# A change to a kernel

A Trainium2 kernel in raw Bass. Each change is traced through the code before it is run; then its result is given, and at the end why.

## The inputs

From the reference program:

~~~python
D_MODEL = 1024
BATCH = 1
SEQ = 128
DEPTH = 1
DEC_BATCH = 1
DEC_SEQ = 2048
PAST_LEN = 256
GRID_W = 64
CHUNK = 128
D_A = 1024
H_A = 4
DH_A = D_A // H_A
D_B = 1024
G_B = 4
DG_B = D_B // G_B
N_IF = 2 * 2 * H_A
N_IN = 5 * D_A + N_IF + 3 * D_B + 2 * D_MODEL
EPS = 1e-6
kernel_name = "hybrid_mlstm_gmlp_diffusion_step"
_drawn_inputs = setup_inputs
def setup_inputs(seed: int = 0) -> dict:
    key = jax.random.key(seed)
    ks = jax.random.split(key, 20)
    nrm = lambda k, shape, s: jax.random.normal(k, shape, jnp.float32) * s
    f_bias = jnp.linspace(3.0, 6.0, H_A, dtype=jnp.float32)
    b_if = jnp.stack([nrm(ks[9], (DEPTH, 2, H_A), 0.1),
                      f_bias + nrm(ks[10], (DEPTH, 2, H_A), 0.1)], axis=2)
    return {
        "x_prompt": nrm(ks[0], (BATCH, SEQ, D_MODEL), 1.0),
        "x_sample": nrm(ks[1], (DEC_BATCH, DEC_SEQ, D_MODEL), 1.0),
        "c": nrm(ks[2], (DEC_BATCH, D_MODEL), 1.0),
        "state_C": nrm(ks[3], (DEC_BATCH, DEPTH, 2, H_A, DH_A, DH_A), 0.5),
        "state_n": nrm(ks[4], (DEC_BATCH, DEPTH, 2, H_A, DH_A), 0.5),
        "state_m": nrm(ks[5], (DEC_BATCH, DEPTH, 2, H_A), 1.0),
        "c_ctx": nrm(ks[6], (D_MODEL,), 1.0),
        "norm_g": 1.0 + nrm(ks[7], (DEPTH, D_MODEL), 0.02),
        "w_ada": nrm(ks[8], (DEPTH, D_MODEL, 3 * D_MODEL), 0.5 * D_MODEL ** -0.5),
        "b_ada": nrm(ks[11], (DEPTH, 3 * D_MODEL), 0.02),
        "w_in": nrm(ks[12], (DEPTH, D_MODEL, N_IN), D_MODEL ** -0.5),
        "b_if": b_if,
        "g_sgu": 1.0 + nrm(ks[13], (DEPTH, D_B), 0.02),
        "w_s": nrm(ks[14], (DEPTH, G_B, CHUNK, CHUNK), CHUNK ** -0.5),
        "b_s": 1.0 + nrm(ks[15], (DEPTH, G_B, CHUNK), 0.1),
        "w_proj_a": nrm(ks[16], (DEPTH, D_A, D_MODEL), D_A ** -0.5),
        "w_proj_b": nrm(ks[17], (DEPTH, D_B, D_MODEL), D_B ** -0.5),
        "w_out": nrm(ks[18], (DEPTH, D_MODEL, D_MODEL), D_MODEL ** -0.5),
        "norm_f": 1.0 + nrm(ks[19], (D_MODEL,), 0.02),
    }
def setup_inputs(seed=0):
    import zlib
    import numpy as np
    out = dict(_drawn_inputs(seed))
    spreads = {}
    factors = {'state_C': 8.0,
     'state_n': 4.378,
     'state_m': 6.591,
     'g_sgu': 8.0,
     'b_s': 4.942,
     'norm_f': 2.84}
    for name, (base, spread) in spreads.items():
        noise = np.random.default_rng([zlib.crc32(name.encode()), seed]).standard_normal(out[name].shape)
        drawn = base * np.exp(spread * noise) if base else spread * noise
        out[name] = __import__('jax').numpy.asarray(drawn.astype(out[name].dtype))
    for name, factor in factors.items():
        out[name] = (out[name] * factor).astype(out[name].dtype)
    return out
~~~

## The kernel

This version passes the check below. Parts that the changes do not touch are left out, as marked.

~~~python
from contextlib import ExitStack
import concourse.bass as bass
from concourse import mybir
F32 = mybir.dt.float32
F32R = mybir.dt.float32r
ALU = mybir.AluOpType
ACT = mybir.ActivationFunctionType
P = 128
D = 1024
KT = D // P
H = 4
DH = D // H
HT = DH // P
N_IF = 2 * 2 * H
CTX = 1
LAT = 16
NC = CTX + LAT
# ... lines 18 to 22 left out
DE = DH + 1
# ... lines 24 to 26 left out
def wait(eng, sem, value):
    if not (isinstance(value, int) and value <= 0):
        eng.wait_ge(sem, value)
passed = []
def wait_alone(eng, sem, value):
    if not isinstance(value, int):
        eng.wait_ge(sem, value)
        eng.sem_inc(passed[-1], 1)
    elif value > 0:
        eng.wait_ge(sem, value)
def build(nc, x_prompt, x_sample, c, state_C, state_n, state_m, c_ctx, norm_g, w_ada, b_ada, w_in, b_if,
# ... lines 38 to 41 left out
    def sem(name, software_dma=False):
        if software_dma:
            return top.enter_context(nc.semaphore(name))
        made = nc.semaphore(name)
        held.append((made, made.__enter__()))
        return held[-1][1]
# ... lines 48 to 50 left out
            def _(pool):
                for _, s in held:
                    pool.sem_clear(s)
        while held:
            held.pop()[0].__exit__(None, None, None)
    def sb(stack, name, shape, dt=F32):
        return stack.enter_context(nc.sbuf_tensor(name, shape, dt))
    def ps(stack, name, shape):
        return stack.enter_context(nc.psum_tensor(name, shape, F32))
    def dram(name, shape):
        return nc.dram_tensor(name, shape, F32, kind="Internal").ap()
    w_in2 = w_in[0]
    qT_d, kT_d, gateA_d, u_d, sga_d, sgb_d, m_d = (
        dram(n, [KT, P, TOK]) for n in
        ("qT_d", "kT_d", "gateA_d", "u_d", "sga_d", "sgb_d", "m_d"))
    v_d = dram("v_d", [TOK, D])
# ... lines 67 to 69 left out
    r_d = dram("r_d", [2 * H, TOK])
    sp_d = dram("sp_d", [2 * H, NC])
    gate_d = dram("gate_d", [2, D])
    with top:
        passed.append(top.enter_context(nc.semaphore("passed")))
        ident = sb(top, "ident", [P, P])
        mask = sb(top, "mask", [P, 2, P])
        modT = sb(top, "modT", [P, 3 * KT, 2])
        modA = sb(top, "modA", [P, KT, 2])
        with ExitStack() as st:
# ... lines 80 to 95 left out
            GRP = 4
# ... lines 97 to 132 left out
                def _(act):
                    act.wait_ge(c_loaded, 64)
                    nc.scalar.activation(csig[:, :, :], cT[:, :, :], ACT.Sigmoid).then_inc(sig_done, 1)
# ... lines 136 to 172 left out
        cols = sb(top, "cols", [P, NC, 6 * H])
        spb = sb(top, "spb", [P, 2 * H, NC])
# ... lines 175 to 177 left out
            ysp = sb(st, "ysp", [P, 2, KT, TOK], F32R)
# ... lines 179 to 199 left out
    hi_done = [sem(f"n_hi_done{s}") for s in range(2)]
    lo_done = [sem(f"n_lo_done{s}") for s in range(2)]
    with ExitStack() as st:
        xt = sb(st, "n_xt", [P, 2, D])
# ... lines 204 to 214 left out
            def _(sp):
                def step(s, n, c, stream, t0):
                    wait_alone(sp, turned[s], n)
                    src = x_prompt[0] if c is None else x_sample[0][bass.ds(c * P, P), :]
                    sp.dma_start(xt[:, s, :], src).then_inc(x_loaded[s], 16)
                chunks(sp, step)
            @block.gpsimd
            def _(pool):
                def step(s, n, c, stream, t0):
                    pool.wait_ge(var_done[s], n + 1)
                    nc.gpsimd.tensor_tensor(ss[:, s, 2:3], ss[:, s, 1:2], ss[:, s, 3:4], ALU.pow).then_inc(rstd_done[s], 1)
                nc.gpsimd.memset(ss[:, :, 3:4], -0.5).then_inc(half_made, 1)
                pool.wait_ge(half_made, 1)
                chunks(pool, step)
            @block.scalar
            def _(act):
                def step(s, n, c, stream, t0):
                    act.wait_ge(x_loaded[s], (n + 1) * 16)
                    nc.scalar.activation(sq[:, :], xt[:, s, :], ACT.Square, accum_out=ss[:, s, 0:1]).then_inc(sq_done[s], 1)
                    act.wait_ge(mod_add[s], n + 1)
                    nc.scalar.activation(hsp[:, 0, :, bass.ds(t0, P)], hx[:, s, :, :], ACT.Copy).then_inc(hi_done[s], 1)
                chunks(act, step)
# ... lines 237 to 255 left out
            def _(pe):
                def step(s, n, c, stream, t0):
                    pe.wait_ge(scaled[s], n + 1)
                    wait(pe, mod_mul[s], n)
                    for k in range(KT):
                        last = nc.tensor.transpose(pt[s][:, k, :], xt[:, s, k * P:(k + 1) * P], ident[:, :])
                    last.then_inc(turned[s], 1)
                chunks(pe, step)
NP = 4
SETS = 2
class Phase:
    def __init__(self, kind, w, cols, outs, gain=None, add=False):
        self.kind, self.w, self.cols, self.outs, self.gain, self.add = kind, w, cols, outs, gain, add
        self.iters = {"if": 1, "nat": H, "mg": KT // (2 * SETS)}.get(kind, KT // SETS)
        blocks = (NC + 1) // 2 if kind == "nat" else NB
        self.last = blocks - 1
# ... lines 272 to 287 left out
    def __init__(self, base, per):
        self.base, self.per = base, per
    def at(self, i, more=0):
        return self.base + more + (self.per * i if self.per else 0)
class Step:
    def __init__(self, e, b, p, done, ready, sig, part, stored):
        self.e, self.b, self.p = e, b, p
        self.done, self.ready, self.sig, self.part, self.stored = done, ready, sig, part, stored
def plan(phases):
    names = ("done", "ready", "sig", "part", "stored")
    base = {n: [0] * NP for n in names}
# ... lines 299 to 304 left out
        per = {n: [sum(adds(n, b) for _, b in ph.steps if b % NP == p) for p in range(NP)] for n in names}
# ... lines 306 to 319 left out
def streamed_products(nc, sem, sb, ps, tag, res, phases):
    planned, stored_total = plan(phases)
    raw_loaded = sem(f"{tag}_raw_loaded")
# ... lines 323 to 328 left out
    part = [sem(f"{tag}_part{p}") for p in range(NP)]
    stored = [sem(f"{tag}_stored{p}", software_dma=True) for p in range(NP)]
    starts_with_if = phases[0].kind == "if"
    with ExitStack() as st:
        raw = sb(st, f"{tag}_raw", [P, KT, 2 * P])
# ... lines 334 to 336 left out
        def walk(eng, body):
            for ph, steps, used in planned:
                if ph.iters == 1:
                    for s in steps:
                        body(ph, s, 0, used)
                else:
                    with eng.Fori(0, ph.iters) as i:
                        for s in steps:
                            body(ph, s, i, used)
# ... lines 346 to 359 left out
        with nc.Block() as block:
            @block.sync
            def _(sp):
                def load(n, columns):
                    wait_alone(sp, w_all_lo, n)
                    for h, src in enumerate(columns):
                        sp.dma_start(raw[:, :, h * P:(h + 1) * P],
                                     src.rearrange("(k p) n -> p k n", p=P)).then_inc(raw_loaded, 16)
# ... lines 368 to 462 left out
            def _(pe):
                def body(ph, s, i, used):
# ... lines 465 to 468 left out
                    for h in range(1 if ph.kind == "if" else 2):
                        if ph.kind == "nat" and 2 * s.b + h >= NC:
                            continue
                        for k in range(KT):
                            for j, (wp, rp) in enumerate(((1, 0), (0, 1), (0, 0))):
# ... lines 474 to 478 left out
                                else:
                                    t0, width = BLOCKS[s.b]
                                    last = nc.tensor.matmul(bank[s.p][h][:, 0:width],
# ... lines 482 to 510 left out
def gate_phase(nc, sem, sb, ps, if_d, b_if, state_m, cols_d, r_d, sp_d, new_m, ident, cols, spb):
    loaded = sem("g_loaded")
# ... lines 513 to 515 left out
    back = sem("g_back")
# ... lines 517 to 519 left out
    with ExitStack() as st:
# ... lines 521 to 529 left out
        bias = sb(st, "g_bias", [H, 2, 2])
# ... lines 531 to 538 left out
        with nc.Block() as block:
            @block.gpsimd
            def _(pool):
                nc.gpsimd.memset(keep[:, :, :, :], 1.0).then_inc(const_rows, 1)
                pool.wait_ge(const_rows, 1)
                nc.gpsimd.memset(keep[:, 0, :, 0:1], 0.0).then_inc(const_rows, 1)
                nc.gpsimd.memset(keep[:, 1, :, P - 1:P], 0.0).then_inc(const_rows, 1)
# ... lines 546 to 569 left out
            def _(pe):
                pe.wait_ge(back, 32)
                for c in range(NC):
                    if c >= 2:
                        pe.wait_ge(taken, c - 1)
                    nc.tensor.transpose(pt[c % 2][:, :], rows[:, c * P:(c + 1) * P],
                                        ident[0:6 * H, 0:6 * H]).then_inc(turned, 1)
# ... lines 577 to 591 left out
            def _(dve):
                dve.wait_ge(const_rows, 3)
                for d in range(2):
# ... lines 595 to 599 left out
                    lat, ctx = slice(CTX * P, TOK), slice(0, CTX * P)
# ... lines 601 to 635 left out
def sgu_phase(nc, sem, sb, ps, vb_d, u_d, w_s, b_s, g_sgu, ident, ysp):
# ... lines 637 to 640 left out
    v_loaded, u_loaded, sq_done, var_done, rstd_done, v_scaled, mixed, mix_read, biased, gated, hi_done, lo_done = (
        two(n) for n in ("v_loaded", "u_loaded", "sq_done", "var_done", "rstd_done", "v_scaled", "mixed",
                         "mix_read", "biased", "gated", "hi_done", "lo_done"))
    with ExitStack() as st:
# ... lines 645 to 648 left out
        vt = sb(st, "s_vt", [P, 2, D])
# ... lines 650 to 652 left out
        yt = sb(st, "s_yt", [P, 2, KT, P])
# ... lines 654 to 660 left out
        with nc.Block() as block:
            @block.sync
            def _(sp):
# ... lines 664 to 668 left out
                def step(s, n, c):
# ... lines 670 to 672 left out
                    sp.dma_start(ut[:, s, :, :], u_d[:, :, bass.ds(c * P, P)].rearrange("k p t -> p k t")
# ... lines 674 to 676 left out
            def _(pool):
                def step(s, n, c):
                    wait_alone(pool, var_done[s], n + 1)
                    nc.gpsimd.tensor_tensor(ss[:, s, 2:3], ss[:, s, 1:2], ss[:, s, 3:4], ALU.pow).then_inc(rstd_done[s], 1)
                nc.gpsimd.memset(ss[:, :, 3:4], -0.5).then_inc(half_made, 1)
                pool.wait_ge(half_made, 1)
                chunks(pool, step)
            @block.scalar
            def _(act):
                def step(s, n, c):
                    act.wait_ge(v_loaded[s], 16 * n + 16)
                    nc.scalar.activation(sq[:, :], vt[:, s, :], ACT.Square, accum_out=ss[:, s, 0:1]).then_inc(sq_done[s], 1)
                    act.wait_ge(rstd_done[s], n + 1)
                    nc.scalar.activation(vt[:, s, :], vt[:, s, :], ACT.Copy, scale=ss[:, s, 2:3]).then_inc(v_scaled[s], 1)
                    act.wait_ge(gated[s], n + 1)
                    nc.scalar.activation(ysp[:, 0, :, bass.ds(c * P, P)], yt[:, s, :, :], ACT.Copy).then_inc(hi_done[s], 1)
                chunks(act, step)
            @block.tensor
            def _(pe):
                pe.wait_ge(const_loaded, 48)
                for g in range(H):
                    last = nc.tensor.transpose(pw[:, g, :], ws[:, g, :], ident[:, :])
                last.then_inc(w_turned, 1)
                pe.wait_ge(w_taken, 1)
                def step(s, n, c):
                    pe.wait_ge(v_scaled[s], n + 1)
                    wait(pe, mix_read[s], n)
                    for k in range(KT):
                        last = nc.tensor.matmul(pm[s][:, k, :], vt[:, s, k * P:(k + 1) * P], wsT[:, k // HT, :],
                                                start=True, stop=True)
                    last.then_inc(mixed[s], 1)
                chunks(pe, step)
            @block.vector
            def _(dve):
                dve.wait_ge(w_turned, 1)
                nc.vector.tensor_copy(wsT[:, :, :], pw[:, :, :]).then_inc(w_taken, 1)
                def step(s, n, c):
                    dve.wait_ge(sq_done[s], n + 1)
                    nc.vector.tensor_scalar(ss[:, s, 1:2], ss[:, s, 0:1], 1.0 / D, EPS, ALU.mult, ALU.add).then_inc(var_done[s], 1)
                    dve.wait_ge(mixed[s], n + 1)
                    wait(dve, lo_done[s], n)
                    for k in range(KT):
                        last = nc.vector.scalar_tensor_tensor(out=yt[:, s, k, :], in0=pm[s][:, k, :], scalar=gcol[:, k:k + 1],
                                                              in1=bsb[:, k // HT, :], op0=ALU.mult, op1=ALU.add)
                    last.then_inc(mix_read[s], 1)
                    dve.wait_ge(mix_read[s], n + 1)
                    dve.wait_ge(u_loaded[s], 16 * n + 16)
                    nc.vector.tensor_tensor(yt[:, s, :, :], yt[:, s, :, :], ut[:, s, :, :], ALU.mult).then_inc(gated[s], 1)
                    dve.wait_ge(hi_done[s], n + 1)
                    nc.vector.tensor_tensor(ysp[:, 1, :, bass.ds(c * P, P)], yt[:, s, :, :],
                                            ysp[:, 0, :, bass.ds(c * P, P)].bitcast(F32), ALU.subtract).then_inc(lo_done[s], 1)
                chunks(dve, step)
def mlstm_phase(nc, sem, sb, ps, qT_d, kT_d, v_d, gate_d, r_d, state_C, state_n, new_C, new_n,
                ident, mask, cols, spb, ysp):
# ... lines 731 to 749 stand in the diff
        kt = sb(st, "m_kt", [P, 2, SL, HT, P])
        vt = sb(st, "m_vt", [P, 2, SL, DE])
        rt = sb(st, "m_rt", [P, 2, SL, P])
        gt = sb(st, "m_gt", [P, 2, HT, P])
        pr = sb(st, "m_pr", [P, 2, P])
# ... lines 755 to 882 stand in the diff
                    elif w.ctx:
                        pe.wait_ge(ctx_c_taken, 2 * w.h + 1)
                    elif d == 0:
                        pe.wait_ge(ctx_c_taken, 2 * w.h + 2)
                        wait(pe, c_updated[1], w.l)
                    else:
                        pe.wait_ge(c_updated[0], w.l + 1)
                    for a in range(HT):
                        if w.ctx:
                            nc.tensor.matmul(pc[:, a, 0:DH], vt[:, d, s, a * P:(a + 1) * P], ke[:, d, :], start=True, stop=True)
                            last = nc.tensor.matmul(pc[:, a, DH:DE], ke[:, d, a * P:(a + 1) * P], vt[:, d, s, DH:DE],
                                                    start=True, stop=True)
                        else:
# ... lines 896 to 927 stand in the diff
                            wait(dve, ctx_stored, 64 * w.h)
                        else:
# ... lines 930 to 1025 stand in the diff
        return [sem(f"o_{name}{s}") for s in range(2)]
    half_made = sem("o_half_made")
    w_loaded, w_hi, w_lo, const_loaded = two("w_loaded"), sem("o_w_hi"), sem("o_w_lo"), sem("o_const")
    m_loaded, x_loaded, m_hi, m_lo, prod, gated, added, sq_done, var_done, rstd_done, out_done = (
        two(n) for n in ("m_loaded", "x_loaded", "m_hi", "m_lo", "prod", "gated", "added", "sq_done",
                         "var_done", "rstd_done", "out_done"))
    stored = [sem(f"o_stored{s}", software_dma=True) for s in range(2)]
    with ExitStack() as st:
        raw = sb(st, "o_raw", [P, 2, D])
        wsp = sb(st, "o_wsp", [P, 2, KT, D], F32R)
        mt = sb(st, "o_mt", [P, 2, KT, P])
        msp = sb(st, "o_msp", [P, 2, 2, KT, P], F32R)
        xt = sb(st, "o_xt", [P, 2, D])
        yt = sb(st, "o_yt", [P, 2, D])
        ot = sb(st, "o_ot", [P, 2, D])
        sq = sb(st, "o_sq", [P, D])
        ss = sb(st, "o_ss", [P, 2, 4])
        gb = sb(st, "o_gb", [P, 2, D])
        nf = sb(st, "o_nf", [P, D])
        pp = [ps(st, f"o_pp{s}", [P, 2, 512]) for s in range(2)]
        def chunks(eng, step):
            step(0, 0, 0, 0, None)
            with eng.Fori(0, LAT // 2) as i:
                step(1, i, 2 * i + 1, 1, 2 * i)
                step(0, i + 1, 2 * i + 2, 1, 2 * i + 1)
        with nc.Block() as block:
            @block.sync
            def _(sp):
                for k in range(KT):
                    if k >= 2:
                        sp.wait_ge(w_lo, k - 1)
                    sp.dma_start(raw[:, k % 2, :], w_out[k * P:(k + 1) * P, :]).then_inc(w_loaded[k % 2], 16)
                sp.dma_start(gb[:, :, :], gate_d.rearrange("(a j) n -> a j n", a=1).broadcast_to([P, 2, D])).then_inc(const_loaded, 16)
                sp.dma_start(nf[:, :], norm_f.rearrange("(a n) -> a n", a=1).broadcast_to([P, D])).then_inc(const_loaded, 16)
                def step(s, n, c, j, lat):
                    wait_alone(sp, m_lo[s], n)
                    sp.dma_start(mt[:, s, :, :], m_d[:, :, bass.ds(c * P, P)].rearrange("k p t -> p k t")).then_inc(m_loaded[s], 16)
                    wait_alone(sp, added[s], n)
                    sp.dma_start(xt[:, s, :], x_prompt[0] if lat is None else x_sample[0][bass.ds(lat * P, P), :]
# ... lines 1065 to 1067 left out
            def _(pool):
                def step(s, n, c, j, lat):
# ... lines 1070 to 1072 left out
                    pool.dma_start(y_prompt[0] if lat is None else y_sample[0][bass.ds(lat * P, P), :], ot[:, s, :]
# ... lines 1074 to 1077 left out
                pool.wait_ge(stored[0], 16 * (LAT // 2 + 1))
                pool.wait_ge(stored[1], 16 * (LAT // 2))
# ... lines 1080 to 1099 left out
            def _(pe):
                pe.wait_ge(w_lo, KT)
                def step(s, n, c, j, lat):
                    pe.wait_ge(m_lo[s], n + 1)
                    wait(pe, gated[s], n)
                    for half in range(2):
                        for k in range(KT):
                            for q, (mp, wp) in enumerate(((1, 0), (0, 1), (0, 0))):
                                last = nc.tensor.matmul(pp[s][:, half, :], msp[:, s, mp, k, :],
# ... lines 1109 to 1151 left out
def kernel(**inputs):
# ... lines 1153 to 1156 left out
    arrays, args = {}, []
    for name in _INS:
        a = _np.ascontiguousarray(inputs[name])
        arrays[f"in_{name}"] = a
        args.append(nc.dram_tensor(f"in_{name}", a.shape, mybir.dt.from_np(a.dtype), kind="ExternalInput").ap())
    for i, shape in enumerate(_OUTS):
        args.append(nc.dram_tensor(f"out_{i}", shape, F32, kind="ExternalOutput").ap())
# ... lines 1164 to 1166 left out
~~~

## The check

Each version is built for the chip and then run in the instruction-level simulator with its race detector on. The run must end, and the outputs must be finite and agree with the reference within bounds. A version can fail by a data race, a semaphore race, a deadlock, NaN or inf, wrong values, a read of memory that it has not written, or a refusal by the build. The simulator fills memory that was never written with NaN and refuses most reads of bytes that still belong to an earlier tile. The race detector takes semaphore waits and drains, with what follows from them, as order. Queue order serves between TensorE's matmuls and transposes, except in the row-tile case below; on another engine it does not order a compute instruction's write after an earlier compute instruction's read, whatever the distance. It also counts as data races, when nothing orders them, two engines on one PSUM bank and 32-partition quadrant, reads included; two matmuls from different row tiles of one tiling mode into one bank and quadrant; and two Pool instructions in which different Q7 cores both read or both write the same 16 partitions, the cores being counted from each operand's start partition. A wait on an engine's compute instruction covers its earlier compute instructions. Most reads of SBUF or PSUM bytes last written under another tensor's name are refused, padding included.

## Change 1, to the kernel above

~~~diff
--- before.py
+++ after.py
@@ -731,19 +731,16 @@
     def per(name, n=2):
         return [sem(f"m_{name}{d}") for d in range(n)]
     SL = 3
-    in_loaded = [[sem(f"m_in_loaded{d}{s}") for s in range(SL)] for d in range(2)]
-    g_loaded = per("g_loaded")
-    st_loaded, st_turned, st_taken = sem("m_st_loaded"), sem("m_st_turned"), sem("m_st_taken")
+    kr_loaded, q_loaded, v_loaded, c_done = ([[sem(f"m_{n}{d}{s}") for s in range(SL)] for d in range(2)]
+                                             for n in ("kr_loaded", "q_loaded", "v_loaded", "c_done"))
+    raw_loaded, n_loaded, st_turned, st_taken = per("raw_loaded"), sem("m_n_loaded"), sem("m_st_turned"), sem("m_st_taken")
     ones_made = sem("m_ones")
-    sk_done, s_read, arg_done, e_done, p_done, ke_done = (per(n) for n in (
-        "sk_done", "s_read", "arg_done", "e_done", "p_done", "ke_done"))
-    inter_done, inter_read, intra_done, x_done, den_done, rec_done = (per(n) for n in (
-        "inter_done", "inter_read", "intra_done", "x_done", "den_done", "rec_done"))
-    c_done = [[sem(f"m_c_done{d}{s}") for s in range(SL)] for d in range(2)]
-    neg_done, c_updated, h_done, hT_done, y_done, hi_done, lo_done = (per(n) for n in (
-        "neg_done", "c_updated", "h_done", "hT_done", "y_done", "hi_done", "lo_done"))
+    (g_loaded, sk_done, masked, e_done, p_done, ke_done, inter_done, inter_read, intra_done, x_done, neg_done, den_done,
+     rec_done, c_updated, h_done, hi_done, lo_done) = (per(n) for n in (
+         "g_loaded", "sk_done", "masked", "e_done", "p_done", "ke_done", "inter_done", "inter_read", "intra_done",
+         "x_done", "neg_done", "den_done", "rec_done", "c_updated", "h_done", "hi_done", "lo_done"))
+    hT_done, gated = sem("m_hT_done"), sem("m_gated")
     ctx_c_taken, ctx_stored = sem("m_ctx_c_taken"), sem("m_ctx_stored", software_dma=True)
-    STEPS = NC
     HALF = LAT // 2
     with ExitStack() as st:
         qt = sb(st, "m_qt", [P, 2, SL, HT, P])
@@ -755,128 +752,137 @@
         ke = sb(st, "m_ke", [P, 2, DH])
         it = sb(st, "m_it", [P, 2, DE])
         xt = sb(st, "m_xt", [P, 2, DE])
+        hs = sb(st, "m_hs", [P, 2, DH])
         dn = sb(st, "m_dn", [P, 2, 2])
-        yt = sb(st, "m_yt", [P, 2, HT, P])
         cc = sb(st, "m_cc", [P, HT, DE])
         hst = sb(st, "m_hst", [P, NC, DH])
         C = sb(st, "m_C", [P, 2 * H, HT, DE])
         psk = [ps(st, f"m_psk{d}", [P, 3, P]) for d in range(2)]
-        pin = [ps(st, f"m_pin{d}", [P, DE]) for d in range(2)]
         pnu = [ps(st, f"m_pnu{d}", [P, DE]) for d in range(2)]
+        pin = ps(st, "m_pin", [P, DE])
+        phT = ps(st, "m_phT", [P, 2, HT, P])
         pc = ps(st, "m_pc", [P, 2, 512])
         raw = hst[:, 0:2 * HT, :].rearrange("p (j a) k -> p j a k", a=HT)
-        if True:
-            with nc.Block() as block:
-                @block.sync
-                def _(sp):
-                    with nc.allow_non_contiguous_dma("normalisers"):
-                        for j in range(2 * H):
-                            d, h = j // H, j % H
-                            sp.dma_start(C[:, j, :, DH], state_n[0, 0, d, h].rearrange("(a p) -> p a", p=P)
-                                         ).then_inc(ones_made, 16)
-                    for j in range(2 * H):
-                        if j >= 2:
-                            sp.wait_ge(st_turned, j - 1)
-                        sp.dma_start(raw[:, j % 2, :, :], state_C[0, 0, j // H, j % H].rearrange("(a p) k -> p a k", p=P)
-                                     ).then_inc(in_loaded[0][j % 2], 16)
-                    sp.wait_ge(ones_made, 2 * H * 16)
-                @block.gpsimd
-                def _(pool):
-                    nc.gpsimd.memset(vt[:, :, :, DH:DE], 1.0).then_inc(st_loaded, 1)
-                    wait_alone(pool, st_loaded, 1)
-                @block.tensor
-                def _(pe):
-                    for j in range(2 * H):
-                        pe.wait_ge(in_loaded[0][j % 2], 16 * (j // 2 + 1))
-                        if j >= 2:
-                            pe.wait_ge(st_taken, j - 1)
-                        for a in range(HT):
-                            for b in range(HT):
-                                last = nc.tensor.transpose(pc[:, j % 2, b * DH + a * P:b * DH + (a + 1) * P],
-                                                           raw[:, j % 2, a, b * P:(b + 1) * P], ident[:, :])
-                        last.then_inc(st_turned, 1)
-                @block.vector
-                def _(dve):
-                    for j in range(2 * H):
-                        dve.wait_ge(st_turned, j + 1)
-                        nc.vector.tensor_copy(C[:, j, :, 0:DH], pc[:, j % 2, :].rearrange("p (b v) -> p b v", b=HT)
-                                              ).then_inc(st_taken, 1)
-        def head_walk(eng, ctx_step, lat_pair):
-            with eng.Fori(0, H) as h:
-                ctx_step(h)
-                for half in range(2):
-                    with eng.Fori(half * (HALF // 2), (half + 1) * (HALF // 2)) as i:
-                        lat_pair(h, i, half)
-        class Where:
-            def __init__(self, d, h, i, sub, half):
-                self.d, self.h = d, h
-                if sub is None:
-                    self.s, self.uses, self.n, self.l, self.c = 2, h, h * STEPS, h * LAT, 0
-                    self.f = h * (HALF + d)
-                    self.join, self.ctx = d == 1, True
-                else:
-                    self.s, self.uses = sub, h * HALF + i
-                    self.l = h * LAT + 2 * i + sub
-                    self.n = h * STEPS + 1 + 2 * i + sub
-                    self.c = CTX + 2 * i + sub if d == 0 else NC - 1 - 2 * i - sub
-                    self.join, self.ctx = half == 1, False
-                    self.f = h * (HALF + d) + d + (2 * i + sub - HALF if half else 0)
-        def walk(eng, stages):
-            def ctx_step(h):
-                for f in stages:
-                    for d in range(2):
-                        f(Where(d, h, 0, None, 0))
-            def lat_pair(h, i, half):
-                for sub in range(2):
-                    for f in stages:
-                        for d in range(2):
-                            f(Where(d, h, i, sub, half))
-            head_walk(eng, ctx_step, lat_pair)
         with nc.Block() as block:
             @block.sync
             def _(sp):
-                def load(w):
-                    d, s, c, h = w.d, w.s, w.c, w.h
-                    wait_alone(sp, c_done[d][s], w.uses)
-                    base = [(qt[:, d, s, :, :], qT_d[bass.ds(HT * h, HT), :, bass.ds(c * P, P)].rearrange("a p t -> p a t")),
-                            (kt[:, d, s, :, :], kT_d[bass.ds(HT * h, HT), :, bass.ds(c * P, P)].rearrange("a p t -> p a t")),
-                            (vt[:, d, s, 0:DH], v_d[bass.ds(c * P, P), bass.ds(h * DH, DH)]),
-                            (rt[:, d, s, :], r_d[bass.ds(H * d + h, 1), bass.ds(c * P, P)].broadcast_to([P, P]))]
-                    for dst, src in base:
-                        sp.dma_start(dst, src).then_inc(in_loaded[d][s], 16)
-                    if w.join:
-                        wait_alone(sp, y_done[d], w.f)
-                        sp.dma_start(gt[:, d, :, :], gate_d[bass.ds(HT * h, HT), :, bass.ds(c * P, P)].rearrange("a p t -> p a t")
-                                     ).then_inc(g_loaded[d], 16)
-                walk(sp, [load])
-            def loaded(eng, w):
-                base = 16 * H if w.d == 0 and not w.ctx else 0
-                eng.wait_ge(in_loaded[w.d][w.s], base + 64 * w.uses + 64)
+                with nc.allow_non_contiguous_dma("normalisers"):
+                    for j in range(2 * H):
+                        d, h = j // H, j % H
+                        sp.dma_start(C[:, j, :, DH], state_n[0, 0, d, h].rearrange("(a p) -> p a", p=P)
+                                     ).then_inc(n_loaded, 16)
+                for j in range(2 * H):
+                    if j >= 2:
+                        sp.wait_ge(st_turned, j - 1)
+                    sp.dma_start(raw[:, j % 2, :, :], state_C[0, 0, j // H, j % H].rearrange("(a p) k -> p a k", p=P)
+                                 ).then_inc(raw_loaded[j % 2], 16)
+                sp.wait_ge(n_loaded, 2 * H * 16)
+            @block.gpsimd
+            def _(pool):
+                nc.gpsimd.memset(vt[:, :, :, DH:DE], 1.0).then_inc(ones_made, 1)
+                pool.wait_ge(ones_made, 1)
             @block.tensor
             def _(pe):
-                def front(w):
-                    d, s = w.d, w.s
-                    loaded(pe, w)
+                for j in range(2 * H):
+                    pe.wait_ge(raw_loaded[j % 2], 16 * (j // 2 + 1))
+                    if j >= 2:
+                        pe.wait_ge(st_taken, j - 1)
+                    for a in range(HT):
+                        for b in range(HT):
+                            last = nc.tensor.transpose(pc[:, j % 2, b * DH + a * P:b * DH + (a + 1) * P],
+                                                       raw[:, j % 2, a, b * P:(b + 1) * P], ident[:, :])
+                    last.then_inc(st_turned, 1)
+            @block.vector
+            def _(dve):
+                for j in range(2 * H):
+                    dve.wait_ge(st_turned, j + 1)
+                    nc.vector.tensor_copy(C[:, j, :, 0:DH], pc[:, j % 2, :].rearrange("p (b v) -> p b v", b=HT)
+                                          ).then_inc(st_taken, 1)
+        class Step:
+            def __init__(self, h, j=None, slot=2, pair=0, join=False):
+                self.h, self.ctx, self.join, self.s = h, j is None, join, slot
+                if j is None:
+                    self.uses, self.n, self.l, self.c = h, h * (LAT + 1), h * LAT, (0, 0)
+                    self.f, self.t = (h * HALF, h * (HALF + 1)), h * (HALF + 1)
+                    self.finish = (1,)
+                else:
+                    self.uses, self.n, self.l = h * HALF + pair, h * (LAT + 1) + 1 + j, h * LAT + j
+                    self.c = (j + CTX, NC - 1 - j)
+                    self.f, self.t = (h * HALF + j - HALF, h * (HALF + 1) + 1 + j - HALF), h * (HALF + 1) + 1 + j - HALF
+                    self.finish = (0, 1) if join else ()
+        def latent(h, at, i=0):
+            return Step(h, 2 * i + at, at % 2, i + at // 2, at >= HALF)
+        def walk(eng, turn):
+            with eng.Fori(0, H) as h:
+                ctx = Step(h)
+                turn(None, ctx, None)
+                turn(ctx, latent(h, 0), None)
+                turn(latent(h, 0), latent(h, 1), ctx)
+                with eng.Fori(0, (HALF - 2) // 2) as i:
+                    for j in (1, 2):
+                        turn(latent(h, j, i), latent(h, j + 1, i), None)
+                turn(latent(h, HALF - 1), latent(h, HALF), None)
+                turn(latent(h, HALF), latent(h, HALF + 1), None)
+                with eng.Fori(0, (HALF - 2) // 2) as i:
+                    for j in (HALF + 1, HALF + 2):
+                        turn(latent(h, j, i), latent(h, j + 1, i), latent(h, j - 1, i))
+                turn(latent(h, LAT - 1), None, latent(h, LAT - 2))
+                turn(None, None, latent(h, LAT - 1))
+        def flat(x):
+            return x.rearrange("p a n -> p (a n)")
+        with nc.Block() as block:
+            @block.sync
+            def _(sp):
+                def turn(cur, w, prev):
+                    if w is None:
+                        return
+                    s, h = w.s, w.h
+                    for d in range(2):
+                        c = w.c[d]
+                        wait_alone(sp, c_done[d][s], w.uses)
+                        for dst, src in ((kt, kT_d), (qt, qT_d)):
+                            sp.dma_start(dst[:, d, s, :, :], src[bass.ds(HT * h, HT), :, bass.ds(c * P, P)]
+                                         .rearrange("a p t -> p a t")).then_inc((kr_loaded if dst is kt else q_loaded)[d][s], 16)
+                        sp.dma_start(rt[:, d, s, :], r_d[bass.ds(H * d + h, 1), bass.ds(c * P, P)].broadcast_to([P, P])
+                                     ).then_inc(kr_loaded[d][s], 16)
+                        sp.dma_start(vt[:, d, s, 0:DH], v_d[bass.ds(c * P, P), bass.ds(h * DH, DH)]
+                                     ).then_inc(v_loaded[d][s], 16)
+                    for d in w.finish:
+                        wait_alone(sp, lo_done[d], w.f[d])
+                        sp.dma_start(gt[:, d, :, :], gate_d[bass.ds(HT * h, HT), :, bass.ds(w.c[d] * P, P)]
+                                     .rearrange("a p t -> p a t")).then_inc(g_loaded[d], 16)
+                walk(sp, turn)
+            def col(w, d, q):
+                return cols[:, bass.ds(w.c[d], 1), bass.ds((2 * q + d) * H + w.h, 1)].rearrange("p a b -> p (a b)")
+            def out_tile(w, d, part):
+                return ysp[:, part, bass.ds(HT * w.h, HT), bass.ds(w.c[d] * P, P)]
+            @block.tensor
+            def _(pe):
+                def scores(w, d):
+                    s = w.s
+                    pe.wait_ge(kr_loaded[d][s], 32 * w.uses + 32)
+                    pe.wait_ge(q_loaded[d][s], 16 * w.uses + 16)
                     wait(pe, ke_done[d], w.n)
                     for a in range(HT):
                         nc.tensor.matmul(psk[d][:, 0, :], kt[:, d, s, a, :], qt[:, d, s, a, :], start=(a == 0), stop=(a == HT - 1))
                     for a in range(HT):
                         last = nc.tensor.transpose(psk[d][:, 1 + a, :], kt[:, d, s, a, :], ident[:, :])
                     last.then_inc(sk_done[d], 1)
-                    if not w.ctx:
-                        wait(pe, c_updated[d], w.l)
-                        wait(pe, inter_read[d], w.l)
-                        for a in range(HT):
-                            last = nc.tensor.matmul(pin[d][:, :], qt[:, d, s, a, :],
-                                                    C[:, bass.ds(H * d + w.h, 1), a, :].rearrange("p a n -> p (a n)"),
-                                                    start=(a == 0), stop=(a == HT - 1))
-                        last.then_inc(inter_done[d], 1)
-                def middle(w):
-                    d, s = w.d, w.s
+                def from_state(w, d):
+                    wait(pe, c_updated[d], w.l)
+                    wait(pe, inter_read[1 - d], w.l + d)
+                    for a in range(HT):
+                        last = nc.tensor.matmul(pin[:, :], qt[:, d, w.s, a, :],
+                                                flat(C[:, bass.ds(H * d + w.h, 1), a, :]),
+                                                start=(a == 0), stop=(a == HT - 1))
+                    last.then_inc(inter_done[d], 1)
+                def within(w, d):
+                    pe.wait_ge(v_loaded[d][w.s], 16 * w.uses + 16)
                     pe.wait_ge(p_done[d], w.n + 1)
                     wait(pe, x_done[d], w.n)
-                    wait(pe, y_done[d], w.f)
-                    nc.tensor.matmul(pnu[d][:, :], pr[:, d, :], vt[:, d, s, :], start=True, stop=True).then_inc(intra_done[d], 1)
+                    nc.tensor.matmul(pnu[d][:, :], pr[:, d, :], vt[:, d, w.s, :], start=True, stop=True).then_inc(intra_done[d], 1)
+                def own_state(w, d):
+                    s = w.s
                     pe.wait_ge(ke_done[d], w.n + 1)
                     if w.ctx and d == 0:
                         wait(pe, c_updated[1], w.l)
@@ -896,32 +902,37 @@
                             last = nc.tensor.matmul(pc[:, a, 0:DE], ke[:, d, a * P:(a + 1) * P], vt[:, d, s, :],
                                                     start=True, stop=True)
                     last.then_inc(c_done[d][s], 1)
-                def back(w):
-                    d = w.d
-                    if w.join:
-                        pe.wait_ge(h_done[d], w.n + 1)
-                        for a in range(HT):
-                            last = nc.tensor.transpose(pnu[d][:, a * P:(a + 1) * P], xt[:, d, a * P:(a + 1) * P], ident[:, :])
-                        last.then_inc(hT_done[d], 1)
-                walk(pe, [front, middle, back])
-            def col(w, q):
-                return cols[:, bass.ds(w.c, 1), bass.ds((2 * q + w.d) * H + w.h, 1)].rearrange("p a b -> p (a b)")
+                def turn(cur, nxt, prev):
+                    for d in range(2):
+                        if cur and not cur.ctx:
+                            from_state(cur, d)
+                        if cur:
+                            within(cur, d)
+                    if cur:
+                        own_state(cur, 0)
+                    if prev and prev.finish:
+                        for d in prev.finish:
+                            pe.wait_ge(h_done[d], prev.n + 1)
+                        wait(pe, gated, prev.t)
+                        for d in prev.finish:
+                            for a in range(HT):
+                                last = nc.tensor.transpose(phT[:, d, a, :], hs[:, d, a * P:(a + 1) * P], ident[:, :])
+                        last.then_inc(hT_done, 1)
+                    if nxt:
+                        scores(nxt, 0)
+                    if cur:
+                        own_state(cur, 1)
+                    if nxt:
+                        scores(nxt, 1)
+                walk(pe, turn)
             @block.vector
             def _(dve):
-                def args(w):
-                    d, s = w.d, w.s
-                    loaded(dve, w)
-                    dve.sem_inc(passed[-1], 1)
-                    nc.vector.scalar_tensor_tensor(out=rt[:, d, s, :], in0=rt[:, d, s, :], scalar=col(w, 0), in1=mask[:, d, :],
-                                                   op0=ALU.add, op1=ALU.add).then_inc(arg_done[d], 1)
-                def probs(w):
-                    d = w.d
+                def probs(w, d):
                     dve.wait_ge(sk_done[d], w.n + 1)
                     dve.wait_ge(e_done[d], w.n + 1)
                     wait(dve, intra_done[d], w.n)
                     nc.vector.tensor_tensor(pr[:, d, :], psk[d][:, 0, :], rt[:, d, w.s, :], ALU.mult).then_inc(p_done[d], 1)
-                def update(w):
-                    d = w.d
+                def update(w, d):
                     dve.wait_ge(c_done[d][w.s], w.uses + 1)
                     if w.ctx:
                         if d == 0:
@@ -930,96 +941,120 @@
                             dve.wait_ge(ctx_stored, 64 * w.h + 32)
                         nc.vector.tensor_copy(cc[:, :, :], pc[:, :, 0:DE]).then_inc(ctx_c_taken, 1)
                     else:
-                        dve.wait_ge(inter_done[d], w.l + 1)
                         Cs = C[:, bass.ds(H * d + w.h, 1), :, :].rearrange("p a b n -> p (a b) n")
                         nc.vector.scalar_tensor_tensor(out=Cs, in0=Cs,
-                                                       scalar=spb[:, bass.ds(H * d + w.h, 1), bass.ds(w.c, 1)].rearrange("p a b -> p (a b)"),
+                                                       scalar=flat(spb[:, bass.ds(H * d + w.h, 1), bass.ds(w.c[d], 1)]),
                                                        in1=pc[:, :, 0:DE], op0=ALU.mult, op1=ALU.add).then_inc(c_updated[d], 1)
-                def num(w):
-                    d = w.d
+                def num(w, d):
                     dve.wait_ge(intra_done[d], w.n + 1)
                     if w.ctx:
                         nc.vector.tensor_copy(xt[:, d, :], pnu[d][:, :]).then_inc(x_done[d], 1)
                     else:
                         dve.wait_ge(inter_read[d], w.l + 1)
                         nc.vector.tensor_tensor(xt[:, d, :], pnu[d][:, :], it[:, d, :], ALU.add).then_inc(x_done[d], 1)
-                    dve.wait_ge(x_done[d], w.n + 1)
-                    nc.vector.scalar_tensor_tensor(out=dn[:, d, 1:2], in0=xt[:, d, DH:DE], scalar=-1.0, in1=col(w, 2),
-                                                   op0=ALU.mult, op1=ALU.max).then_inc(neg_done[d], 1)
-                    dve.wait_ge(neg_done[d], w.n + 1)
-                    nc.vector.tensor_tensor(dn[:, d, 0:1], dn[:, d, 1:2], xt[:, d, DH:DE], ALU.max).then_inc(den_done[d], 1)
-                    dve.wait_ge(den_done[d], w.n + 1)
-                    nc.vector.reciprocal(dn[:, d, 1:2], dn[:, d, 0:1]).then_inc(rec_done[d], 1)
-                def out(w):
-                    d = w.d
+                def den(w):
+                    for d in range(2):
+                        dve.wait_ge(x_done[d], w.n + 1)
+                        nc.vector.scalar_tensor_tensor(out=dn[:, d, 1:2], in0=xt[:, d, DH:DE], scalar=-1.0, in1=col(w, d, 2),
+                                                       op0=ALU.mult, op1=ALU.max).then_inc(neg_done[d], 1)
+                    for d in range(2):
+                        dve.wait_ge(neg_done[d], w.n + 1)
+                        nc.vector.tensor_tensor(dn[:, d, 0:1], dn[:, d, 1:2], xt[:, d, DH:DE], ALU.max).then_inc(den_done[d], 1)
+                    for d in range(2):
+                        dve.wait_ge(den_done[d], w.n + 1)
+                        nc.vector.reciprocal(dn[:, d, 1:2], dn[:, d, 0:1]).then_inc(rec_done[d], 1)
+                def out(w, d):
                     dve.wait_ge(rec_done[d], w.n + 1)
-                    mine = hst[:, bass.ds(w.c, 1), :].rearrange("p a n -> p (a n)")
-                    if w.join:
+                    mine = flat(hst[:, bass.ds(w.c[d], 1), :])
+                    if d in w.finish:
                         if w.ctx:
-                            dve.wait_ge(h_done[0], w.h * STEPS + 1)
+                            dve.wait_ge(h_done[0], w.n + 1)
                         else:
-                            dve.wait_ge(h_done[1 - d], w.h * STEPS + 1 + HALF)
-                        nc.vector.scalar_tensor_tensor(out=xt[:, d, 0:DH], in0=xt[:, d, 0:DH], scalar=dn[:, d, 1:2], in1=mine,
+                            dve.wait_ge(h_done[1 - d], w.h * (LAT + 1) + 1 + HALF)
+                        wait(dve, hT_done, w.t)
+                        nc.vector.scalar_tensor_tensor(out=hs[:, d, :], in0=xt[:, d, 0:DH], scalar=dn[:, d, 1:2], in1=mine,
                                                        op0=ALU.mult, op1=ALU.add).then_inc(h_done[d], 1)
                     else:
                         nc.vector.tensor_scalar(mine, xt[:, d, 0:DH], dn[:, d, 1:2], None, ALU.mult).then_inc(h_done[d], 1)
-                def gated(w):
-                    d = w.d
-                    if w.join:
-                        dve.wait_ge(hT_done[d], w.f + 1)
-                        dve.wait_ge(g_loaded[d], 16 * w.f + 16)
-                        wait(dve, lo_done[d], w.f)
-                        nc.vector.tensor_tensor(yt[:, d, :, :], pnu[d][:, 0:DH].rearrange("p (a t) -> p a t", a=HT),
-                                                gt[:, d, :, :], ALU.mult).then_inc(y_done[d], 1)
-                def low(w):
-                    d = w.d
-                    if w.join:
-                        dve.wait_ge(hi_done[d], w.f + 1)
-                        nc.vector.tensor_tensor(ysp[:, 1, bass.ds(HT * w.h, HT), bass.ds(w.c * P, P)], yt[:, d, :, :],
-                                                ysp[:, 0, bass.ds(HT * w.h, HT), bass.ds(w.c * P, P)].bitcast(F32),
-                                                ALU.subtract).then_inc(lo_done[d], 1)
-                walk(dve, [args, probs, update, num, out, gated, low])
+                def gate(w):
+                    dve.wait_ge(hT_done, w.t + 1)
+                    for d in w.finish:
+                        dve.wait_ge(g_loaded[d], 16 * w.f[d] + 16)
+                    ds = slice(w.finish[0], 2)
+                    nc.vector.tensor_tensor(gt[:, ds, :, :], phT[:, ds, :, :], gt[:, ds, :, :], ALU.mult).then_inc(gated, 1)
+                def turn(cur, nxt, prev):
+                    if cur:
+                        num(cur, 0)
+                        num(cur, 1)
+                        den(cur)
+                        update(cur, 0)
+                        out(cur, 0)
+                        out(cur, 1)
+                    if prev and prev.finish:
+                        gate(prev)
+                    if nxt:
+                        probs(nxt, 0)
+                    if cur:
+                        update(cur, 1)
+                    if nxt:
+                        probs(nxt, 1)
+                walk(dve, turn)
             @block.scalar
             def _(act):
-                def exps(w):
-                    d = w.d
-                    act.wait_ge(arg_done[d], w.n + 1)
-                    nc.scalar.activation(rt[:, d, w.s, :], rt[:, d, w.s, :], ACT.Exp).then_inc(e_done[d], 1)
-                def inter(w):
-                    d = w.d
-                    if not w.ctx:
-                        act.wait_ge(inter_done[d], w.l + 1)
-                        wait(act, x_done[d], w.n)
-                        nc.scalar.activation(it[:, d, :], pin[d][:, :], ACT.Copy, scale=col(w, 1)).then_inc(inter_read[d], 1)
-                def keys(w):
-                    d = w.d
+                def weights(w, d):
+                    act.wait_ge(masked[d], w.n + 1)
+                    nc.scalar.activation(rt[:, d, w.s, :], rt[:, d, w.s, :], ACT.Exp, bias=col(w, d, 0)).then_inc(e_done[d], 1)
+                def inter(w, d):
+                    act.wait_ge(inter_done[d], w.l + 1)
+                    wait(act, x_done[d], w.n)
+                    nc.scalar.activation(it[:, d, :], pin[:, :], ACT.Copy, scale=col(w, d, 1)).then_inc(inter_read[d], 1)
+                def keys(w, d):
                     act.wait_ge(p_done[d], w.n + 1)
-                    if w.ctx or w.s == 0:
-                        wait(act, c_done[d][1], w.h * HALF if w.ctx else w.uses)
-                        if not w.ctx:
-                            act.wait_ge(c_done[d][2], w.h + 1)
+                    if w.ctx:
+                        wait(act, c_done[d][1], w.h * HALF)
+                    elif w.s == 0:
+                        wait(act, c_done[d][1], w.uses)
+                        act.wait_ge(c_done[d][2], w.h + 1)
                     else:
                         act.wait_ge(c_done[d][0], w.uses + 1)
                     end = 0 if d else P - 1
                     nc.scalar.activation(ke[:, d, :], psk[d][:, 1:3, :].rearrange("p a t -> p (a t)"), ACT.Copy,
                                          scale=rt[:, d, w.s, end:end + 1]).then_inc(ke_done[d], 1)
-                def high(w):
-                    d = w.d
-                    if w.join:
-                        act.wait_ge(y_done[d], w.f + 1)
-                        nc.scalar.activation(ysp[:, 0, bass.ds(HT * w.h, HT), bass.ds(w.c * P, P)], yt[:, d, :, :],
-                                             ACT.Copy).then_inc(hi_done[d], 1)
-                walk(act, [exps, keys, inter, high])
+                def turn(cur, nxt, prev):
+                    if nxt:
+                        weights(nxt, 0)
+                        weights(nxt, 1)
+                    if cur and not cur.ctx:
+                        inter(cur, 0)
+                        inter(cur, 1)
+                    for d in prev.finish if prev else ():
+                        act.wait_ge(gated, prev.t + 1)
+                        nc.scalar.activation(out_tile(prev, d, 0), gt[:, d, :, :], ACT.Copy).then_inc(hi_done[d], 1)
+                    if nxt:
+                        keys(nxt, 0)
+                        keys(nxt, 1)
+                walk(act, turn)
             @block.gpsimd
             def _(pool):
-                with pool.Fori(0, H) as h:
-                    for d in range(2):
-                        wait_alone(pool, ctx_c_taken, 2 * h + d + 1)
-                        pool.dma_start(new_C[0, 0, d][bass.ds(h, 1)].rearrange("a (v p) k -> p (a v) k", p=P),
-                                       cc[:, :, 0:DH]).then_inc(ctx_stored, 16)
-                        with nc.allow_non_contiguous_dma("normalisers"):
-                            pool.dma_start(new_n[0, 0, d][bass.ds(h, 1)].rearrange("a (v p) -> p (a v)", p=P),
-                                           cc[:, :, DH]).then_inc(ctx_stored, 16)
+                def turn(cur, nxt, prev):
+                    if nxt:
+                        for d in range(2):
+                            wait_alone(pool, kr_loaded[d][nxt.s], 32 * nxt.uses + 32)
+                            nc.gpsimd.tensor_tensor(rt[:, d, nxt.s, :], rt[:, d, nxt.s, :], mask[:, d, :], ALU.add
+                                                    ).then_inc(masked[d], 1)
+                    if cur and cur.ctx:
+                        for d in range(2):
+                            wait_alone(pool, ctx_c_taken, 2 * cur.h + d + 1)
+                            pool.dma_start(new_C[0, 0, d][bass.ds(cur.h, 1)].rearrange("a (v p) k -> p (a v) k", p=P),
+                                           cc[:, :, 0:DH]).then_inc(ctx_stored, 16)
+                            with nc.allow_non_contiguous_dma("normalisers"):
+                                pool.dma_start(new_n[0, 0, d][bass.ds(cur.h, 1)].rearrange("a (v p) -> p (a v)", p=P),
+                                               cc[:, :, DH]).then_inc(ctx_stored, 16)
+                    for d in prev.finish if prev else ():
+                        wait_alone(pool, hi_done[d], prev.f[d] + 1)
+                        nc.gpsimd.tensor_tensor(out_tile(prev, d, 1), gt[:, d, :, :], out_tile(prev, d, 0).bitcast(F32),
+                                                ALU.subtract).then_inc(lo_done[d], 1)
+                walk(pool, turn)
                 pool.wait_ge(ctx_stored, 64 * H)
 def out_phase(nc, sem, sb, ps, m_d, w_out, gate_d, x_prompt, x_sample, norm_f, y_prompt, y_sample):
     def two(name):
~~~

### Trace

1. The diff, hunk by hunk.
 - Semaphores: `in_loaded` splits into `kr_loaded`, `q_loaded`, `v_loaded`; the state loads get `raw_loaded`, `n_loaded`; `masked`, `gated`, a single `hT_done`; `arg_done`, `s_read`, `y_done` go.
 - Buffers: `hs` is added and `yt` dropped; `pin` becomes one tile and `phT` is new.
 - The first block (state load, transposes) keeps its shape.
 - `Step`/`walk`: a software-pipelined turn(cur, nxt, prev).
 - sync, PE, DVE, ACT and Pool bodies are rewritten; Pool now does the mask add and the low part.

2. PSUM space. `psk` [P,3,P] is 1536 B, one bank each: 2. `pnu` [P,257] is 1028 B each: 2. `pin` 1028 B, `phT` [P,2,2,128] = 2048 B, `pc` 4096 B. If tensors are packed by bytes: 3072+2056+1028+2048+4096 = 12300 B under 16384, but straddling would then matter; the old layout was 3072+2056+2056+4096 = 11280. The old code needed `pc` halves of 512 fp32 aligned to a bank, because a `[P, DE]` matmul must stay in one bank, so allocation is by bank. By bank: 2+2+1+1+2 = 8 of 8. It fits.

3. SBUF growth: `yt` [P,2,2,128] is 2048 B and `hs` [P,2,256] is 2048 B. The sum does not grow.

4. Walk counts. Context: n = 17h. Latent j: n = 17h+1+j. The first loop with i in 0..2 (HALF=8, (8-2)//2=3) covers cur j=1,2 → 1..6, nxt 2..7. Then cur 7, nxt 8; cur 8, nxt 9; the second loop cur 9,10+2i → 9..14, nxt 10..15, prev 8..13; then cur 15, prev 14; then prev 15. Every step occurs once as nxt, once as cur. prev covers ctx and 8..15. `latent(h, at, i)`: uses = 8h+i+at//2; for j=2i+at, j//2 = i+at//2. Slot at%2. join at>=8: in the first loop at+1 reaches 3 at most, giving join False for j up to 7, correct; in the second, at is 8 at least. Correct.

5. Finishing counts. f for d=0: 8h+j-8; d=1: same. Context's `self.f` = (8h, 8h), with finish (1,), and latent joins each finish both. Per head d=0 has 8 finishes, d=1 has 8+1=9. For d=1 the base should be 9h for ctx and 9h+1+j-8 for latents. The printed pair is `(h * HALF, h * (HALF + 1))` for ctx: f[1]=9h. Latent: `(h * HALF + j - HALF, h * (HALF + 1) + 1 + j - HALF), h*(HALF+1)+1+j-HALF` gives f[1]=9h+1+j-8 and t the same. The first reading of equal values was wrong; the counts match.

6. gt reload. sync loads `gt[d]` for w (nxt) after `lo_done[d] >= f[d]`, so the prior Pool subtract, which read gt, is done; it waited on `hi_done`, ACT having read gt too. DVE's in-place gate precedes both. Does the sync queue deadlock? Loads for nxt=j come after waiting lo of j-1, which is prev two turns later. Sync at turn (cur j-1, nxt j) waits lo_done of j-1; lo of j-1 happens in turn (cur j, nxt j+1, prev j-1). On PE that turn needs only data of j: kt, qt, rt, vt, issued before the gt wait. The gate of j-1 comes in turn T(cur j): PE reaches transposes of prev after own_state(cur,0); gate needs g_loaded for j-1, loaded earlier. But does anything before gate in T(cur j) need nxt j+1 loads, which sync issues after the wait? DVE: num, den, update, out, gate, then probs(nxt). PE: the transposes precede scores(nxt,0). ACT is different: `weights(nxt,0)`, `weights(nxt,1)` precede `inter(cur)` and the high copy. weights(nxt=j+1) needs masked, which needs `kr_loaded` of j+1, which sync issues after gt of j, which waits `lo_done` of j-1, which follows hi of j-1, which ACT does after weights(j+1). Is this a cycle?

7. Check at j=9. Sync, turn (cur 8, nxt 9): loads for 9, then gt of 9 waits `lo_done[0] >= f`, f[0]=8h+1: the finish of 8 must be complete. Next sync turn (cur 9, nxt 10): loads of 10 follow in the queue. The finish of 8 occurs in turn (cur 9, nxt 10, prev 8). There ACT begins with `weights(nxt=10, 0)`, waiting masked[0] >= n(10)+1. Pool's turn first waits `kr_loaded[0][0]` for 10. Sync cannot issue that load until `lo_done[0] >= 1`. Pool's subtract for 8 comes after its mask add for 10 in the same turn. So Pool waits on kr of 10, sync waits on lo of 8, and lo of 8 is Pool's own later instruction.

8. Confirm that sync really blocks. h is a loop register, so w.f[0] is an expression, equal to 1 at h=0, j=9. `lo_done[0]` is incremented only by Pool's subtract. Its count before the finish of 8 is 0, since ctx finishes only d=1. The wait `lo_done[0] >= 1` is therefore unsatisfied until step 8's finish.

9. Are gt loads placed after the other loads of the same w only? Yes: within the turn, the `for d in w.finish` loop ends it, and kr of 10 is in the next `turn`. No other engine loads `kt` or `rt`. Pool's order in the turn is `if nxt: ... wait_alone(pool, kr_loaded...)` first, `for d in prev.finish` last. In Pool's turn (cur 8, nxt 9), prev is None (`turn(latent(h, HALF), latent(h, HALF + 1), None)`), so step 8 is not finished earlier. The cycle holds: sync→lo of 8→Pool→kr of 10→sync.

10. The context and j=8 for contrast: sync for j=8 waits `lo_done[1] >= 1`, from the ctx finish in turn (latent 0, latent 1, ctx), whose loads came long before. No block there.

11. Races before that point. `pin` is shared: `from_state(0)` waits `inter_read[1] >= l`, `from_state(1)` waits `inter_read[0] >= l+1`; closed. `rt` mask add, Exp with bias, then probs on `e_done` are chained. vt ones are under the same tensor, ended by the first block. `raw` in hst is last read by PE before st_turned and the block end. `psk[d]` rewrites wait `ke_done`, which follows `p_done`. `phT` rewriting waits `gated`. `hs` rewriting waits `hT_done`. `dn` rewrites by the next step: `out` of the preceding step reads dn[1:2]; the next `neg` waits x_done, whose num waited `intra_done`, and PE's `within` waits p_done of that step; probs(nxt) follows `out` on DVE and, through update(cur,1) or gate, no wait on h_done is guaranteed. But `p_done` is a later DVE instruction, and a wait on it covers earlier ones, so num's wait on intra_done closes it.

12. Forecast: nothing found earlier races surely, and the cycle at head 0, latent steps 8 to 10, does not depend on timing. Sync, Pool and then all others stop. A deadlock is expected.

Verdict before the run: it deadlocks (chance of passing: 4 in 100).

### Result

The version deadlocked.

~~~text
DeadlockException: Deadlock detected!
simulate(): machine quiescent with 14 timeline(s) still parked — deadlock:
  Core 0: SP waits for PL, PL waits for SP.
  The program has branches, so an instruction said to be still to come may never run.
  Core 0: SP is stuck at I-7316 (EventSemaphore, just before kernel.py:852): m_lo_done0 (Sem119) is 0 and must be >= 1. PL I-9732 (TensorTensor, kernel.py:1055) would add 1, but comes 8 instructions after I-9717, where PL is stuck; 3 more instructions would add to it.
  Core 0: PL is stuck at I-9717 (EventSemaphore, just before kernel.py:1043): m_kr_loaded00 (Sem218) is 160 and must be >= 192. SP I-7050 (DMACopy, kernel.py:844) adds 16 on each pass of its loop, and SP is stuck in that loop at I-7316; 7 more instructions would add to it.
  Core 0: DVE is stuck at I-8599 (TensorTensor, kernel.py:954): m_inter_read0 (Sem105) is 9 and must be >= 10. ACT I-9028 (Activation, kernel.py:1010) adds 1 on each pass of its loop, and ACT is stuck in that loop at I-11832; 7 more instructions would add to it.
  Core 0: ACT is stuck at I-11832 (FusedRegOps, just before kernel.py:1006): m_masked0 (Sem252) is 11 and must be >= 12. PL I-9587 (TensorTensor, kernel.py:1043) adds 1 on each pass of its loop, and PL is stuck in that loop at I-9717; 
~~~

## Trying a fix

Step 7 found this: SP awaits `m_lo_done0` at 1 for latent 9's gate load, while PL awaits `m_kr_loaded00` at 192, latent 10's load (160 arrived). The repair must let SP issue the next step's loads first; reordering Pool alone would leave ACT's `weights` ahead of `hi_done`.

~~~diff
--- before.py
+++ after.py
@@ -835,8 +835,6 @@
             def _(sp):
                 def turn(cur, w, prev):
-                    if w is None:
-                        return
-                    s, h = w.s, w.h
-                    for d in range(2):
+                    for d in range(2) if w else ():
+                        s, h = w.s, w.h
                         c = w.c[d]
                         wait_alone(sp, c_done[d][s], w.uses)
@@ -848,7 +846,7 @@
                         sp.dma_start(vt[:, d, s, 0:DH], v_d[bass.ds(c * P, P), bass.ds(h * DH, DH)]
                                      ).then_inc(v_loaded[d][s], 16)
-                    for d in w.finish:
-                        wait_alone(sp, lo_done[d], w.f[d])
-                        sp.dma_start(gt[:, d, :, :], gate_d[bass.ds(HT * h, HT), :, bass.ds(w.c[d] * P, P)]
+                    for d in cur.finish if cur else ():
+                        wait_alone(sp, lo_done[d], cur.f[d])
+                        sp.dma_start(gt[:, d, :, :], gate_d[bass.ds(HT * cur.h, HT), :, bass.ds(cur.c[d] * P, P)]
                                      .rearrange("a p t -> p a t")).then_inc(g_loaded[d], 16)
                 walk(sp, turn)
~~~

Latent 10's loads now precede the gate load of 9, whose wait on latent 8's low part is met in that same turn. The gate is used one turn later. Removing the early return lets the turn with `cur` 15 and no next step load gate 15. Counts and tile sizes stay the same. The remaining risk is a race or wrong value in the second half of a head, which the deadlock may have hidden. Chance of passing: 83 in 100.

The patched version passed the check.

The run confirms that SP's reordered gate load ends the cycle and that no second fault shows; the patched version was not run on a chip. The patch cures the fault and undoes nothing else of the change. It gives up some lead: the context's and latent 8's gate loads could be issued a turn earlier. Neither hunk was tested alone. The try's "must" is too strong: by the printed lines, putting Pool's subtract ahead of its mask adds, together with ACT's `inter` and high copy ahead of its `weights`, would also break the cycle; that was not run.

## Why change 1 failed

An in-order stream may wait only for work that needs nothing queued behind that wait. Before the change each step's stages ran out before the next step's, so `y_done` needed only loads already issued.

By the code each wait blocks its own instruction stream, and the Trainium skill's page on debugging hangs lists an unsatisfiable set of semaphore waits as a cause. A chip would hang too; not run.

The trace in hindsight. The forecast was right, by the real cause. Steps 7 to 9 decided it, and the message confirms their pair of waits.

Step 5: "d=1: same" and "(8h, 8h)" are false; f[1] is 9h for the context and 9h + 1 + j − 8 for a latent step, as the same step then corrects. Step 6: "Loads for nxt=j come after waiting lo of j-1" holds of the gate load alone, since the other loads of j stand before that wait. "prev two turns later" is false; step j−1 is prev in the very next turn, (cur j, nxt j+1), which the step itself names further on. "On PE that turn needs only data of j" does not hold even up to the transposes of prev: `from_state(cur, 1)` waits for `inter_read[0]`, which ACT raises only after `weights(nxt, 0)` and `weights(nxt, 1)`, and these need loads of j+1; `scores(nxt, 0)` and `scores(nxt, 1)` later in that turn wait for loads of j+1 too.

The first result settles step 6's open question about a cycle. It could not test the races that step 11 closes for the later turns; the patched version ran through those turns and passed.

To carry over. When a software pipeline puts a buffer reload on the load queue behind a wait for a late stage, check whether the engine that signals this stage, or any engine that it waits for on the way, first waits for loads queued behind that wait, and run the counts for the first turn in which the wait is not yet met.
